# A change to a kernel

A Trainium2 kernel in Tile for eight cores. Each change is traced through the code before it is run; then its result is given, and at the end why.

## The inputs

From the reference program:

~~~python
D_MODEL = 2048
BATCH = 1
SEQ = 256
DEPTH = 1
DEC_BATCH = 1
DEC_SEQ = 512
PAST_LEN = 128
H_A = 8
DK_A = 128
DV_A = 128
W_A = H_A * DV_A
CONV_DIM = 2 * H_A * DK_A + H_A * DV_A
KCONV = 5
CHUNK = 64
H_B = 8
Q_LORA = 1536
KV_LORA = 512
D_NOPE = 128
D_ROPE = 64
DV_B = 128
W_B = H_B * DV_B
Q_BLOCK = 128
ROPE_THETA = 10000.0
EPS = 1e-6
IN_SPLITS = (CONV_DIM, W_A, H_A, H_A, H_A, H_A, Q_LORA, KV_LORA, D_ROPE, W_B, D_MODEL, D_MODEL)
N_IN = sum(IN_SPLITS)
kernel_name = 'hybrid_gdn_mla_gated_encoder'
_drawn_inputs = setup_float32
def setup_float32(seed: int = 0) -> dict:
    key = jax.random.key(0)
    ks = jax.random.split(key, 24)
    nrm = lambda k, shape, fan: jax.random.normal(k, shape, jnp.float32) * (fan ** -0.5)
    gain = lambda k, shape: 1.0 + 0.02 * jax.random.normal(k, shape, jnp.float32)
    def dt_bias(k):
        dt = jnp.exp(jax.random.uniform(k, (DEPTH, H_A), jnp.float32) * (math.log(0.1) - math.log(0.001)) + math.log(0.001))
        return dt + jnp.log(-jnp.expm1(-dt))
    def a_log(k):
        return jnp.log(jax.random.uniform(k, (DEPTH, H_A), jnp.float32, 1.0, 16.0))
    return {
        'x_prompt': jax.random.normal(ks[0], (BATCH, SEQ, D_MODEL), jnp.float32),
        'x_sample': jax.random.normal(ks[1], (DEC_BATCH, DEC_SEQ, D_MODEL), jnp.float32),
        'norm_in': gain(ks[2], (DEPTH, D_MODEL)),
        'w_in': nrm(ks[3], (DEPTH, D_MODEL, N_IN), D_MODEL),
        'conv_w': nrm(ks[4], (DEPTH, KCONV, CONV_DIM), KCONV),
        'a_log_f': a_log(ks[5]),
        'dt_bias_f': dt_bias(ks[6]),
        'a_log_b': a_log(ks[7]),
        'dt_bias_b': dt_bias(ks[8]),
        'o_norm_a': gain(ks[9], (DEPTH, DV_A)),
        'q_a_norm': gain(ks[10], (DEPTH, Q_LORA)),
        'w_q_b': nrm(ks[11], (DEPTH, Q_LORA, H_B * (D_NOPE + D_ROPE)), Q_LORA),
        'kv_a_norm': gain(ks[12], (DEPTH, KV_LORA)),
        'w_kv_b': nrm(ks[13], (DEPTH, KV_LORA, H_B * (D_NOPE + DV_B)), KV_LORA),
        'w_pa': nrm(ks[14], (DEPTH, W_A, D_MODEL), W_A),
        'w_pb': nrm(ks[15], (DEPTH, W_B, D_MODEL), W_B),
        'w_out': nrm(ks[16], (DEPTH, D_MODEL, D_MODEL), D_MODEL),
        'norm_f': gain(ks[17], (D_MODEL,)),
    }
def setup_float32(seed=0):
    import zlib
    import numpy as np
    out = dict(_drawn_inputs(seed))
    spreads = {}
    factors = {'norm_in': 5.514, 'o_norm_a': 28.193, 'q_a_norm': 8.0, 'kv_a_norm': 8.0, 'norm_f': 7.974}
    for name, (base, spread) in spreads.items():
        noise = np.random.default_rng([zlib.crc32(name.encode()), seed]).standard_normal(out[name].shape)
        drawn = base * np.exp(spread * noise) if base else spread * noise
        out[name] = __import__('jax').numpy.asarray(drawn.astype(out[name].dtype))
    for name, factor in factors.items():
        out[name] = (out[name] * factor).astype(out[name].dtype)
    return out
def setup_inputs():
    return {k: jnp.asarray(v).astype(jnp.bfloat16) for k, v in setup_float32(0).items()}
~~~

## The kernel

This version passes the check below.

~~~python
from contextlib import ExitStack
import ml_dtypes
import numpy as np
from concourse import bass, mybir
from concourse.libnrt import PhysicalAddress, get_dma_mask_from_physical, logical_to_physical_core_id
BF = mybir.dt.bfloat16
F32 = mybir.dt.float32
AF = mybir.ActivationFunctionType
ALU = mybir.AluOpType
AX = mybir.AxisListType.X
ET = mybir.EngineType
GROUP = [list(range(8))]
EPS = 1e-6
NT = 6
ALL = ("core_a", "core_b", "hbm")
SEGS = ((0, 256), (256, 512))
def input_shard_spec():
    return {
        "w_q_b": (None, None, ALL),
        "w_kv_b": (None, None, ALL),
        "w_pa": (None, None, ALL),
        "w_pb": (None, None, ALL),
        "w_out": (None, None, ALL),
        "a_log_f": (None, ALL),
        "a_log_b": (None, ALL),
        "dt_bias_f": (None, ALL),
        "dt_bias_b": (None, ALL),
        "norm_f": (ALL,),
    }
def _consts():
    i = np.arange(128)
    tri = np.stack([(i[:, None] <= i[None, :]), (i[:, None] >= i[None, :])]).astype(np.float32)
    lv = []
    for b in (1, 2, 4, 8, 16, 32, 64):
        j, c = i[:, None], i[None, :]
        same = (j // (2 * b)) == (c // (2 * b))
        f = same & ((j // b) % 2 == 0) & ((c // b) % 2 == 1)
        lv.append(np.stack([f, f.T]))
    lv = np.stack(lv).astype(np.float32)
    pos = np.concatenate([np.arange(256), np.arange(512)]).astype(np.float32)
    inv = (10000.0 ** (-np.arange(0, 64, 2, dtype=np.float32) / 64)).astype(np.float32)
    ang = pos[:, None] * inv[None, :]
    cs = np.stack([np.cos(ang), np.sin(ang)]).astype(np.float32)
    cs = cs.reshape(2, 6, 128, 32).transpose(2, 0, 1, 3).copy()
    return tri, lv, cs
def kernel(tc, ins, outs):
    nc = tc.nc
    with ExitStack() as es:
        pid = nc.partition_id()
        R = es.enter_context(tc.sbuf_pool(name="R", bufs=1))
        C = es.enter_context(tc.sbuf_pool(name="c", bufs=1))
        W = es.enter_context(tc.sbuf_pool(name="wk", bufs=1))
        RO = es.enter_context(tc.sbuf_pool(name="rot", bufs=2))
        PS = es.enter_context(tc.psum_pool(name="ps", bufs=3))
        es.enter_context(tc.manual_schedule(engines={ET.PE, ET.Activation, ET.DVE, ET.SP}))
        _body(tc, nc, ins, outs, pid, R, C, W, RO, PS)
def _body(tc, nc, ins, outs, pid, R, C, W, RO, PS):
    bf = ml_dtypes.bfloat16
    tri_np, lv_np, cs_np = _consts()
    cb = np.concatenate([np.eye(128, dtype=np.float32), lv_np.transpose(2, 0, 1, 3).reshape(128, 14 * 128),
                         tri_np.transpose(1, 0, 2).reshape(128, 256),
                         (tri_np.transpose(1, 0, 2).reshape(128, 256) - 1) * 30000], axis=1)
    cb_d = nc.inline_tensor(cb.astype(bf))
    cf_d = nc.inline_tensor(np.concatenate([tri_np.transpose(1, 0, 2).reshape(128, 256), cs_np.reshape(128, 384)], axis=1).copy())
    w_in = ins["w_in"][0]
    V, S, G, T, SY = nc.vector, nc.scalar, nc.gpsimd, nc.tensor, nc.sync
    K = 1024
    def psum(tag, shape, dt=F32, bufs=3):
        return PS.tile(shape, dt, tag=tag, name=tag, bufs=bufs)
    zer = C.tile([128, 512], BF, name="zer")
    G.memset(zer[:], 0.0)
    xs = R.tile([96, 2048], BF, offset=68 * K, name="xs")
    SY.dma_start(out=xs[0:32, :], in_=ins["x_prompt"][0, bass.ds(pid * 32, 32), :])
    SY.dma_start(out=xs[32:96, :], in_=ins["x_sample"][0, bass.ds(pid * 64, 64), :])
    cbt = C.tile([128, 128 + 1792 + 512], BF, name="cbt")
    SY.dma_start(out=cbt[:, 0:128], in_=cb_d[:, 0:128])
    ginb = C.tile([128, 16], BF, name="ginb")
    SY.dma_start(out=ginb[:], in_=ins["norm_in"].rearrange("o (k p) -> p (o k)", p=128))
    ident = cbt[:, 0:128]
    lv = cbt[:, 128:1920].rearrange("p (l d c) -> p l d c", l=7, d=2)
    trib = cbt[:, 1920:2176].rearrange("p (d c) -> p d c", d=2)
    mneg = cbt[:, 2176:2432].rearrange("p (d c) -> p d c", d=2)
    gin = C.tile([128, 16], F32, name="gin")
    def load_w(slot, off, cols=128):
        wt = R.tile([128, 16, cols], BF, offset=(24 + 4 * slot) * K, name=f"w{off}")
        SY.dma_start(out=wt[:], in_=w_in[:, bass.ds(pid * cols + off, cols)].rearrange("(k p) c -> p k c", p=128))
        return wt
    O_A, O_Q, O_R, O_GA, O_GB, O_MA, O_MB = 4096, 4128, 6176, 3072, 6240, 7264, 9312
    wk = load_w(0, 1024)
    ones = C.tile([128, 128], BF, name="ones")
    G.memset(ones[:], 1.0)
    onesf = C.tile([128, 128], F32, name="onesf")
    G.memset(onesf[:], 1.0)
    pidg = nc.gpsimd.partition_id()
    raws = []
    for s in range(3):
        rw = [R.tile([128, n + 4], BF, offset=108 * K + s * 1600 + sg * 544, name=f"raw{s}{sg}") for sg, (_, n) in enumerate(SEGS)]
        for sg, (_, n) in enumerate(SEGS):
            G.memset(rw[sg][:, 0:2], 0.0)
            G.memset(rw[sg][:, n + 2:n + 4], 0.0)
        raws.append(rw)
    xg = [R.tile([128, 8, 4, 96], BF, offset=6 * K * j, name=f"xg{j}") for j in range(4)]
    ss = C.tile([96, 2], F32, name="ss")
    rs = C.tile([96, 1], F32, name="rs")
    def xn(sg, k):
        return xg[k // 4][:, :, k % 4, 0:32] if sg == 0 else xg[k // 4][:, :, k % 4, 32:96]
    mhalf = C.tile([128, 16], F32, name="mhalf")
    G.memset(mhalf[:], -0.5)
    def rsqrt(out, in_, bias):
        if bias:
            G.tensor_scalar(out=out, in0=in_, scalar1=bias, scalar2=1.0, op0=ALU.add, op1=ALU.mult)
            in_ = out
        n = int(np.prod(out.shape[1:]))
        mh = mhalf[0:out.shape[0], 0:n]
        if len(out.shape) == 3:
            mh = mh.rearrange("p (a b) -> p a b", a=out.shape[1])
        G.tensor_tensor(out=out, in0=in_, in1=mh, op=ALU.pow)
    R2048 = float(np.sqrt(2048.0))
    warm = C.tile([128, 1], F32, name="warm")
    S.activation(out=warm[:], in_=zer[:, 0:1], func=AF.Exp)
    junk = [R.tile([96, 1024], BF, offset=(60 + 2 * j) * K, name=f"junk{j}") for j in range(2)]
    S.activation(out=junk[0][:], in_=xs[:, 0:1024], func=AF.Square, scale=1.0 / R2048, accum_out=ss[:, 0:1])
    V.tensor_tensor_reduce(out=junk[1][:], in0=xs[:, 1024:2048], in1=xs[:, 1024:2048], scale=1.0 / 2048, scalar=0.0,
                           op0=ALU.mult, op1=ALU.add, accum_out=ss[:, 1:2])
    V.scalar_tensor_tensor(out=rs[:], in0=ss[:, 0:1], scalar=EPS, in1=ss[:, 1:2], op0=ALU.add, op1=ALU.add)
    rsqrt(rs[:], rs[:], 0.0)
    V.tensor_copy(out=gin[:], in_=ginb[:])
    xsend = [R.tile([128, 4, 96], BF, offset=64 * K + 768 * j, name=f"xsend{j}") for j in range(4)]
    with tc.collective(replica_groups=GROUP, shared_outs=[x[:] for x in xg], sems=4) as cc:
        def xscale(j):
            V.tensor_scalar(out=xs[:, j * 512:(j + 1) * 512], in0=xs[:, j * 512:(j + 1) * 512], scalar1=rs[:], scalar2=None, op0=ALU.mult)
        pts = {}
        def xtr(j):
            pts[j] = psum("gd", [128, 4, 96], BF)
            for kk in range(4):
                T.transpose(pts[j][:, kk, :], xs[:, (4 * j + kk) * 128:(4 * j + kk + 1) * 128], ident[0:96, 0:96])
        xscale(0)
        xscale(1)
        xtr(0)
        for j in range(4):
            if j < 3:
                xtr(j + 1)
            pt = pts[j]
            for kk in range(2):
                k = 4 * j + kk
                S.activation(out=xsend[j][:, kk, :], in_=pt[:, kk, :], func=AF.Copy, scale=gin[:, k:k + 1])
            V.tensor_tensor(out=xsend[j][:, 2:4, :], in0=pt[:, 2:4, :],
                            in1=gin[:, 4 * j + 2:4 * j + 4].unsqueeze(2).broadcast_to((128, 2, 96)), op=ALU.mult)
            if j < 2:
                xscale(j + 2)
            if j == 3:
                gate = R.tile([128, 2], BF, offset=28 * K, name="gate")
                V.tensor_copy(out=gate[:], in_=xsend[3][:, 2, 0:2])
            inc = cc.remote_dma_broadcast_einops(xg[j][:].rearrange("p r k t -> p r (k t)"), xsend[j][:].rearrange("p k t -> p (k t)"),
                                                 remote_sem=cc.sems[j], repeat="R p f -> S p R f")
            cc.wait_inc(cc.sems[j], inc, acquire=[xg[j][:]])
    wq_a = R.tile([128, 16, 128], BF, offset=28 * K, name="wq_a")
    for h in range(2):
        SY.dma_start(out=wq_a[:, 8 * h:8 * h + 8, :],
                     in_=w_in[h * 1024:h * 1024 + 1024, bass.ds(pid * 128, 128)].rearrange("(k p) c -> p k c", p=128))
    cw = C.tile([128, 3, 5], BF, name="cw")
    cwf = C.tile([128, 3, 5], F32, name="cwf")
    for s in (1, 0, 2):
        SY.dma_start(out=cw[:, s, :], in_=ins["conv_w"][0][:, bass.ds(pid * 128 + s * 1024, 128)].rearrange("k c -> c k"))
    wabr = C.tile([128, 16, 96], BF, name="wabr")
    SY.dma_start(out=wabr[:, :, 0:64], in_=w_in[:, O_R:O_R + 64].rearrange("(k p) c -> p k c", p=128))
    SY.dma_start(out=wabr[:, :, 64:96], in_=w_in[:, O_A:O_A + 32].rearrange("(k p) c -> p k c", p=128))
    wv = load_w(2, 2048)
    wlat = load_w(3, O_Q, 256)
    SY.dma_start(out=cbt[:, 128:], in_=cb_d[:, 128:])
    cft = C.tile([128, 640], F32, name="cft")
    SY.dma_start(out=cft[:], in_=cf_d[:, :])
    tri = cft[:, 0:256].rearrange("p (d c) -> p d c", d=2)
    cs = cft[:, 256:640].rearrange("p (a t c) -> p a t c", a=2, t=NT)
    hp = C.tile([128, 4], F32, name="hp")
    hpb = C.tile([128, 4], BF, name="hpb")
    for n, k in enumerate(("a_log_f", "a_log_b", "dt_bias_f", "dt_bias_b")):
        SY.dma_start(out=hpb[:, n:n + 1], in_=ins[k].broadcast_to((128, 1)))
    onab = C.tile([128, 1], BF, name="onab")
    SY.dma_start(out=onab[:], in_=ins["o_norm_a"].rearrange("o p -> p o"))
    lgain = C.tile([128, 16], BF, name="lgain")
    SY.dma_start(out=lgain[:, 0:12], in_=ins["q_a_norm"].rearrange("o (k p) -> p (o k)", p=128))
    SY.dma_start(out=lgain[:, 12:16], in_=ins["kv_a_norm"].rearrange("o (k p) -> p (o k)", p=128))
    lg2 = C.tile([128, 2], F32, name="lg2")
    def project(wt, evac, c0=0, segs=(0, 1)):
        for sg in segs:
            n = SEGS[sg][1]
            pp = psum("acc", [128, n])
            for k in range(16):
                T.matmul(pp[:], lhsT=wt[:, k, c0:c0 + 128], rhs=xn(sg, k), start=(k == 0), stop=(k == 15))
                if k % 4 == 3:
                    if k == 15:
                        evac(pp, sg)
                    yield 4 * n / 1950.0
    def run(gen):
        for _ in gen:
            pass
    chan = [W.tile([128, 768], BF, name=f"ch{s}") for s in range(3)]
    caccs = {}
    def ev_conv(s):
        def ev(pp, sg):
            t0, n = SEGS[sg]
            raw = raws[s][sg]
            S.activation(out=raw[:, 2:n + 2], in_=pp[:], func=AF.Copy)
            if sg == 0:
                caccs[s] = R.tile([128, 768], F32, offset=(105 if s == 0 else 102) * K, name=f"cacc{s}")
            acc = caccs[s]
            V.tensor_scalar(out=acc[:, t0:t0 + n], in0=raw[:, 0:n], scalar1=cwf[:, s, 0:1], scalar2=None, op0=ALU.mult)
            for k in range(1, 5):
                V.scalar_tensor_tensor(out=acc[:, t0:t0 + n], in0=raw[:, k:k + n], scalar=cwf[:, s, k:k + 1],
                                       in1=acc[:, t0:t0 + n], op0=ALU.mult, op1=ALU.add)
        return ev
    def silu(s):
        acc = caccs[s]
        th = RO.tile([128, 768], BF, name="th", bufs=1)
        S.activation(out=th[:], in_=acc[:], func=AF.Tanh, scale=0.5)
        V.scalar_tensor_tensor(out=chan[s][:], in0=th[:], scalar=1.0, in1=acc[:], op0=ALU.add, op1=ALU.mult)
    ktok = W.tile([128, NT, 128], BF, name="ktok")
    qtok = W.tile([128, NT, 128], BF, name="qtok")
    vtok = W.tile([128, NT, 128], BF, name="vtok")
    kT = W.tile([128, 768], BF, name="kT")
    qT = W.tile([128, 768], BF, name="qT")
    def l2_a(s):
        sq = RO.tile([128, 768], BF, name="sq")
        V.tensor_tensor(out=sq[:], in0=chan[s][:], in1=chan[s][:], op=ALU.mult)
        return sq
    def l2_b(s, sq):
        pp = psum("gd", [128, NT])
        for t in range(NT):
            T.matmul(pp[:, t:t + 1], lhsT=sq[:, t * 128:(t + 1) * 128], rhs=ones[:, 0:1], start=True, stop=True)
        nss = W.tile([128, NT], F32, name=f"nss{s}")
        nrs = W.tile([128, NT], F32, name=f"nrs{s}")
        m = 128.0 if s == 0 else 1.0
        V.tensor_scalar(out=nss[:], in0=pp[:], scalar1=m, scalar2=4 * EPS * m, op0=ALU.mult, op1=ALU.add)
        rsqrt(nrs[:], nss[:], 0.0)
        pt = psum("gd", [128, NT, 128], BF)
        for t in range(NT):
            T.transpose(pt[:, t, :], chan[s][:, t * 128:(t + 1) * 128], ident)
        return pt, nrs
    def l2_c(s, pt, nrs):
        V.tensor_tensor(out=(qtok, ktok)[s][:], in0=pt[:], in1=nrs[:].unsqueeze(2).broadcast_to((128, NT, 128)), op=ALU.mult)
    def l2_d(s):
        src, dst = (qtok, ktok)[s], (qT, kT)[s]
        pt = psum("gd", [128, 768], BF)
        for t in range(NT):
            T.transpose(pt[:, t * 128:(t + 1) * 128], src[:, t, :], ident)
        S.activation(out=dst[:], in_=pt[:], func=AF.Copy)
    acc4 = {sg: psum("acc", [128, n]) for sg, (_, n) in enumerate(SEGS)}
    V.tensor_copy(out=cwf[:], in_=cw[:])
    for j in range(4):
        for sg in range(2):
            for k in range(4 * j, 4 * j + 4):
                T.matmul(acc4[sg][:], lhsT=wk[:, k, :], rhs=xn(sg, k), start=(k == 0), stop=(k == 15))
            if j == 3:
                ev_conv(1)(acc4[sg], sg)
    LW = 2 * 768 + 24
    lat_t = {}
    sg_t = [W.tile([128, 768], BF, name=f"sg{i}") for i in range(2)]
    gm = [W.tile([128, 768], BF, name=f"gm{m}") for m in range(4)]
    tail = {}
    def allgather(dst, src, pat="R p f -> S p R f"):
        with tc.collective(replica_groups=GROUP, shared_outs=[dst], sems=1) as cc:
            (recv,) = cc.sems
            inc = cc.remote_dma_broadcast_einops(dst, src, remote_sem=recv, repeat=pat)
            cc.wait_inc(recv, inc, acquire=[dst])
    def f_lat():
        lsendf = R.tile([128, LW // 2], F32, offset=96 * K, name="lsend")
        lsend = lsendf[:].bitcast(BF)
        sqs = [RO.tile([128, 768], BF, name="sq") for m in range(2)]
        for m in range(2):
            def ev(pp, sg, m=m):
                t0, n = SEGS[sg]
                V.tensor_scalar(out=lsend[:, m * 768 + t0:m * 768 + t0 + n], in0=pp[:], scalar1=lg2[:, m:m + 1], scalar2=None, op0=ALU.mult)
                S.activation(out=sqs[m][:, t0:t0 + n], in_=pp[:], func=AF.Square)
            yield from project(wlat, ev, c0=m * 128)
        yield 0.5
        st = psum("acc", [128, NT, 2])
        for t in range(NT):
            for m in range(2):
                T.matmul(st[:, t, m:m + 1], lhsT=sqs[m][:, t * 128:(t + 1) * 128], rhs=ones[:, 0:1], start=True, stop=True)
        V.tensor_copy(out=lsendf[:, 768:LW // 2], in_=st[:].rearrange("p t m -> p (t m)"))
        latgf = R.tile([128, 8, LW // 2], F32, offset=56 * K, name="latg")
        allgather(latgf[:], lsendf[:])
        lat_t["f"] = latgf
        yield 0.4
    wgm = []
    def f_gates():
        wgm.append(load_w(2, O_MB, 256))
        for i, wt in enumerate((wga, wgb)):
            def ev(pp, sg, i=i):
                t0, n = SEGS[sg]
                th = RO.tile([128, 512], BF, name="thg")
                S.activation(out=th[:, 0:n], in_=pp[:], func=AF.Tanh, scale=0.5)
                V.scalar_tensor_tensor(out=sg_t[i][:, t0:t0 + n], in0=th[:, 0:n], scalar=1.0, in1=pp[:], op0=ALU.add, op1=ALU.mult)
            yield from project(wt, ev)
            if i == 0:
                V.tensor_scalar(out=sg_t[0][:], in0=sg_t[0][:], scalar1=ona[:], scalar2=None, op0=ALU.mult)
    def f_gm():
        wgm.append(load_w(0, O_MA, 256))
        for m in range(4):
            def ev(pp, sg, m=m):
                t0, n = SEGS[sg]
                S.activation(out=gm[m][:, t0:t0 + n], in_=pp[:], func=AF.Tanh, scale=0.5)
                V.tensor_scalar(out=gm[m][:, t0:t0 + n], in0=gm[m][:, t0:t0 + n], scalar1=0.5, scalar2=0.5, op0=ALU.mult, op1=ALU.add)
            yield from project(wgm[m // 2], ev, c0=(m % 2) * 128)
    att = {}
    def att_head():
        latgf = lat_t["f"]
        latg = latgf[:].rearrange("p r f -> p (r f)").bitcast(BF).rearrange("p (r f) -> p r f", r=8)
        lst = latgf[:, :, 768:LW // 2]
        lss = W.tile([128, 2, NT], F32, name="lss")
        l2 = W.tile([128, 2, 12], F32, name="l2")
        V.tensor_reduce(out=l2[:, 0, :], in_=lst[:, 0:6, :].rearrange("p r f -> p f r"), axis=AX, op=ALU.add)
        V.tensor_reduce(out=l2[:, 1, :], in_=lst[:, 6:8, :].rearrange("p r f -> p f r"), axis=AX, op=ALU.add)
        V.tensor_reduce(out=lss[:].rearrange("p a t -> p (a t)"), in_=l2[:].rearrange("p a (t m) -> p (a t) m", m=2), axis=AX, op=ALU.add)
        lrs = W.tile([128, 2, NT], F32, name="lrs")
        V.tensor_scalar(out=lss[:, 0, :], in0=lss[:, 0, :], scalar1=1.0 / 1536, scalar2=None, op0=ALU.mult)
        V.tensor_scalar(out=lss[:, 1, :], in0=lss[:, 1, :], scalar1=1.0 / 512, scalar2=None, op0=ALU.mult)
        rsqrt(lrs[:], lss[:], EPS)
        att["lrs"], att["latg"] = lrs, latg
    def f_proj():
        lrs, latg = att["lrs"], att["latg"]
        def lat(j, t):
            return latg[:, j // 2, (j % 2) * 768 + t * 128:(j % 2) * 768 + (t + 1) * 128]
        qt = R.tile([128, NT, 256], BF, offset=87 * K, name="qt")
        kt = R.tile([128, NT, 256], BF, offset=90 * K, name="kt")
        vt = R.tile([128, NT, 128], BF, offset=93 * K, name="vt")
        G.memset(qt[:, :, 192:256], 0.0)
        G.memset(kt[:, :, 192:256], 0.0)
        qpe = R.tile([128, NT, 64], F32, offset=96768, name="qpe")
        for t in range(NT):
            pk = psum("acc", [128, 256])
            for j in range(4):
                T.matmul(pk[:], lhsT=lat(12 + j, t), rhs=wkv[:, j, :], start=(j == 0), stop=(j == 3))
            S.activation(out=kt[:, t, 0:128], in_=pk[:, 0:128], func=AF.Copy, scale=lrs[:, 1, t:t + 1])
            V.tensor_scalar(out=vt[:, t, :], in0=pk[:, 128:256], scalar1=lrs[:, 1, t:t + 1], scalar2=None, op0=ALU.mult)
            yield 0.55
            pq = psum("acc", [128, 192])
            for j in range(12):
                T.matmul(pq[:], lhsT=lat(j, t), rhs=wq[:, j, :], start=(j == 0), stop=(j == 11))
                if j == 5:
                    yield 0.6
            S.activation(out=qt[:, t, 0:128], in_=pq[:, 0:128], func=AF.Copy, scale=lrs[:, 0, t:t + 1])
            V.tensor_scalar(out=qpe[:, t, :], in0=pq[:, 128:192], scalar1=lrs[:, 0, t:t + 1], scalar2=None, op0=ALU.mult)
            yield 0.6
        wp = {}
        for nm in ("w_pb", "w_pa"):
            wp[nm] = R.tile([128, 8, 256], BF, offset=(56 + 4 * len(wp)) * K, name=nm)
            SY.dma_start(out=wp[nm][:], in_=ins[nm][0].rearrange("(k p) c -> p k c", p=128))
        wo = R.tile([128, 16, 256], BF, offset=64 * K, name="wo")
        SY.dma_start(out=wo[:], in_=ins["w_out"][0].rearrange("(k p) c -> p k c", p=128))
        gf = W.tile([128, 256], BF, name="gf")
        SY.dma_start(out=gf[:], in_=ins["norm_f"].rearrange("(o c) -> o c", o=1).broadcast_to((128, 256)))
        tail.update(wp=wp, wo=wo, gf=gf)
        yield 0.01
        for src, dst in ((abr[:, :, 0:64], kt), (qpe, qt)):
            t1, t2 = src[:, :, 0:32], src[:, :, 32:64]
            a = RO.tile([128, NT, 32], F32, name="ra", bufs=1)
            b = RO.tile([128, NT, 32], F32, name="rb", bufs=1)
            G.tensor_tensor(out=a[:], in0=t1, in1=cs[:, 0], op=ALU.mult)
            G.tensor_tensor(out=b[:], in0=t2, in1=cs[:, 1], op=ALU.mult)
            G.tensor_tensor(out=dst[:, :, 128:160], in0=a[:], in1=b[:], op=ALU.subtract)
            a2 = RO.tile([128, NT, 32], F32, name="ra2", bufs=1)
            b2 = RO.tile([128, NT, 32], F32, name="rb2", bufs=1)
            e2 = G if dst is kt else V
            e2.tensor_tensor(out=a2[:], in0=t1, in1=cs[:, 1], op=ALU.mult)
            e2.tensor_tensor(out=b2[:], in0=t2, in1=cs[:, 0], op=ALU.mult)
            e2.tensor_tensor(out=dst[:, :, 160:192], in0=a2[:], in1=b2[:], op=ALU.add)
        tr = {}
        for n, (nm, src, c0) in enumerate((("k", kt, 0), ("kp", kt, 128), ("q", qt, 0), ("qp", qt, 128))):
            pt = psum("acc", [128, 768], BF)
            for t in range(NT):
                T.transpose(pt[:, t * 128:(t + 1) * 128], src[:, t, c0:c0 + 128], ident)
            dst = R.tile([128, 768], BF, offset=96 * K + 1536 * n, name=f"T{nm}")
            if n % 2 == 0:
                V.tensor_copy(out=dst[:], in_=pt[:])
            else:
                S.activation(out=dst[:], in_=pt[:], func=AF.Copy)
            tr[nm] = dst
            yield 0.45
        att.update(tr=tr, vt=vt)
    def f_soft():
        tr, vt = att["tr"], att["vt"]
        ob = W.tile([128, 768], BF, name="ob")
        sc = float(192 ** -0.5)
        st = {}
        def scores(t):
            k0, nk = (0, 2) if t < 2 else (2, 4)
            ksl = slice(k0 * 128, (k0 + nk) * 128)
            qsl = slice(t * 128, (t + 1) * 128)
            pp = psum("acc", [128, nk * 128])
            T.matmul(pp[:], lhsT=tr["q"][:, qsl], rhs=tr["k"][:, ksl], start=True, stop=False)
            T.matmul(pp[:], lhsT=tr["qp"][:, qsl], rhs=tr["kp"][:, ksl], start=False, stop=True)
            mx = RO.tile([128, 1], F32, name="mx")
            V.reduce_max(out=mx[:], in_=pp[:], axis=AX)
            V.tensor_scalar(out=mx[:], in0=mx[:], scalar1=-sc, scalar2=None, op0=ALU.mult)
            pb = RO.tile([128, 512], BF, name="pb")
            sm = RO.tile([128, 1], F32, name="sm")
            S.activation(out=pb[:, 0:nk * 128], in_=pp[:], func=AF.Exp, scale=sc, bias=mx[:], accum_out=sm[:])
            V.reciprocal(out=sm[:], in_=sm[:])
            V.tensor_scalar(out=pb[:, 0:nk * 128], in0=pb[:, 0:nk * 128], scalar1=sm[:], scalar2=None, op0=ALU.mult)
            st[t] = (k0, nk, pb)
        def ptrans(t):
            k0, nk, pb = st[t]
            pt = psum("acc", [128, nk * 128], BF)
            for k in range(nk):
                T.transpose(pt[:, k * 128:(k + 1) * 128], pb[:, k * 128:(k + 1) * 128], ident)
            pT = RO.tile([128, 512], BF, name="pT")
            S.activation(out=pT[:, 0:nk * 128], in_=pt[:], func=AF.Copy)
            st[t] = (k0, nk, pT)
        def pv(t):
            k0, nk, pT = st[t]
            qsl = slice(t * 128, (t + 1) * 128)
            po = psum("acc", [128, 128])
            for k in range(nk):
                T.matmul(po[:], lhsT=vt[:, k0 + k, :], rhs=pT[:, k * 128:(k + 1) * 128], start=(k == 0), stop=(k == nk - 1))
            V.scalar_tensor_tensor(out=ob[:, qsl], in0=po[:], scalar=0.5, in1=sg_t[1][:, qsl], op0=ALU.mult, op1=ALU.mult)
        for i in range(NT + 2):
            if i < NT:
                scores(i)
                yield 0.5
            if 0 <= i - 1 < NT:
                ptrans(i - 1)
                yield 0.3
            if 0 <= i - 2 < NT:
                pv(i - 2)
                yield 0.3
        obg = R.tile([128, 8, 768], BF, offset=80 * K + 512, name="obg")
        allgather(obg[:], ob[:])
        tail["obg"] = obg
    def f_mix(a, m, ratio):
        debt = 0.0
        for c in a:
            yield c
            debt += c * ratio
            while debt > 0:
                c = next(m, None)
                if c is None:
                    break
                debt -= c
                yield c
    def chain():
        yield from f_lat()
        yield from f_gates()
        att_head()
        g = f_gm()
        for _ in range(3):
            yield next(g)
        yield from f_mix(f_proj(), g, 0.15)
        yield from f_mix(f_soft(), g, 1.5)
        yield from g
    filler = chain()
    fstate = [0.0]
    def fill(us):
        fstate[0] += us
        while fstate[0] > 0:
            c = next(filler, None)
            if c is None:
                fstate[0] = 0.0
                return
            fstate[0] -= c
    wga = load_w(0, O_GA)
    def stepped(gen, at):
        for i, _ in enumerate(gen):
            if i in at:
                at[i]()
    sq, nt = {}, {}
    def silu_sq(s):
        silu(s)
        sq[s] = l2_a(s)
    asend = R.tile([96, 100], F32, offset=72 * K, name="asend")
    G.memset(asend[:, 64:68], 0.0)
    def abr_own():
        pp = psum("acc", [96, 96])
        for k in range(16):
            T.matmul(pp[:], lhsT=xsend[k // 4][:, k % 4, :], rhs=wabr[:, k, :], start=(k == 0), stop=(k == 15))
        S.activation(out=asend[:, 0:64], in_=pp[:, 0:64], func=AF.Copy)
        S.activation(out=asend[:, 68:100], in_=pp[:, 64:96], func=AF.Copy)
    stepped(project(wq_a, ev_conv(0)), {5: lambda: silu_sq(1), 6: abr_own})
    araw = R.tile([96, 8, 100], F32, offset=73 * K, name="araw")
    allgather(araw[:], asend[:])
    G.tensor_copy(out=araw[:, :, 64:68], in_=araw[:, :, 68:100].rearrange("p r (f h) -> p r f h", f=4)[:, :, :, bass.ds(pidg, 1)].rearrange("p r f o -> p r (f o)"))
    abr = W.tile([128, NT, 68], F32, name="abr")
    for a in range(4):
        SY.dma_start(out=abr[32 * a:32 * a + 32, 0:2, :], in_=araw[0:32, a:8:4, 0:68])
    for a in range(2):
        SY.dma_start(out=abr[64 * a:64 * a + 64, 2:6, :], in_=araw[32:96, a:8:2, 0:68])
    stepped(project(wv, ev_conv(2)), {4: lambda: nt.update(k=l2_b(1, sq[1])), 5: lambda: l2_c(1, *nt["k"]),
                                      6: lambda: silu_sq(0)})
    wgb = load_w(1, O_GB)
    V.tensor_copy(out=lg2[:], in_=lgain[:, bass.ds(pid * 2, 2)])
    wq = R.tile([128, 12, 192], BF, offset=80 * K + 512, name="wq")
    SY.dma_start(out=wq[:], in_=ins["w_q_b"][0].rearrange("(k p) c -> p k c", p=128))
    wkv = R.tile([128, 4, 256], BF, offset=85 * K, name="wkv")
    SY.dma_start(out=wkv[:], in_=ins["w_kv_b"][0].rearrange("(k p) c -> p k c", p=128))
    V.tensor_copy(out=hp[:], in_=hpb[:])
    ona = C.tile([128, 1], F32, name="ona")
    V.tensor_scalar(out=ona[:], in0=onab[:], scalar1=0.5, scalar2=None, op0=ALU.mult)
    beta = W.tile([128, 2, NT], F32, name="beta")
    S.activation(out=beta[:], in_=abr[:, :, 66:68].rearrange("p t d -> p d t"), func=AF.Tanh, scale=0.5)
    V.tensor_scalar(out=beta[:], in0=beta[:], scalar1=0.5, scalar2=0.5, op0=ALU.mult, op1=ALU.add)
    xgt = W.tile([128, 2, NT], F32, name="xgt")
    sp = W.tile([128, 2, NT], F32, name="sp")
    for d in range(2):
        V.tensor_scalar(out=xgt[:, d, :], in0=abr[:, :, 64 + d], scalar1=hp[:, 2 + d:3 + d], scalar2=None, op0=ALU.add)
    nal = W.tile([128, 2], F32, name="nal")
    S.activation(out=nal[:], in_=hp[:, 0:2], func=AF.Exp)
    S.activation(out=sp[:], in_=xgt[:], func=AF.Abs)
    S.activation(out=sp[:], in_=sp[:], func=AF.Exp, scale=-1.0)
    S.activation(out=sp[:], in_=sp[:], func=AF.Ln, bias=1.0)
    fill(1.0)
    nt["q"] = l2_b(0, sq[0])
    l2_d(1)
    fill(1.0)
    l2_c(0, *nt["q"])
    V.scalar_tensor_tensor(out=xgt[:], in0=xgt[:], scalar=0.0, in1=sp[:], op0=ALU.max, op1=ALU.add)
    g = W.tile([128, 2, NT], F32, name="g")
    for d in range(2):
        V.tensor_scalar(out=g[:, d, :], in0=xgt[:, d, :], scalar1=nal[:, d:d + 1], scalar2=-1.0, op0=ALU.mult, op1=ALU.mult)
    ghb = W.tile([128, 2, NT], BF, name="ghb")
    glb = W.tile([128, 2, NT], BF, name="glb")
    V.tensor_copy(out=ghb[:], in_=g[:])
    V.tensor_tensor(out=glb[:], in0=g[:], in1=ghb[:], op=ALU.subtract)
    silu(2)
    fill(1.5)
    pc = psum("gd", [128, 24])
    for d in range(2):
        T.matmul(pc[:, d * 6:d * 6 + 6], lhsT=tri[:, d, :], rhs=g[:, d, :], start=True, stop=True)
    T.matmul(pc[:, 12:24], lhsT=onesf[:], rhs=g[:].rearrange("p d t -> p (d t)"), start=True, stop=True)
    gc = W.tile([128, 24], F32, name="gc")
    V.tensor_copy(out=gc[:], in_=pc[:])
    egc = W.tile([128, 24], F32, name="egc")
    S.activation(out=egc[:], in_=gc[:], func=AF.Exp)
    kd = W.tile([128, 12], F32, name="kd")
    V.tensor_tensor(out=kd[:], in0=gc[:, 12:24], in1=gc[:, 0:12], op=ALU.subtract)
    S.activation(out=kd[:], in_=kd[:], func=AF.Exp)
    fill(1.0)
    l2_d(0)
    fill(1.0)
    pt = psum("gd", [128, 768], BF)
    for t in range(NT):
        T.transpose(pt[:, t * 128:(t + 1) * 128], chan[2][:, t * 128:(t + 1) * 128], ident)
    S.activation(out=vtok[:].rearrange("p t c -> p (t c)"), in_=pt[:], func=AF.Copy, scale=0.5)
    pgs = [psum("ot", [128, 2, 128], bufs=2), psum("ot", [128, 4, 128], bufs=2)]
    TP = ((0, 2), (2, 4))
    for (t0, n), pg in zip(TP, pgs):
        for u in range(n):
            sl = slice((t0 + u) * 128, (t0 + u + 1) * 128)
            T.matmul(pg[:, u, :], lhsT=kT[:, sl], rhs=kT[:, sl], start=True, stop=True)
    E, qe, AT, aT, ke, kdec = {}, {}, {}, {}, {}, {}
    for d in range(2):
        E[d] = R.tile([128, 6, 128], BF, offset=44 * K + 1536 * d, name=f"E{d}")
        AT[d] = R.tile([128, 6, 128], BF, offset=47 * K + 1536 * d, name=f"AT{d}")
        aT[d] = R.tile([128, 6, 128], BF, offset=50 * K + 1536 * d, name=f"aT{d}")
        ke[d] = R.tile([128, 6, 128], BF, offset=53 * K + 1536 * d, name=f"ke{d}")
        qe[d] = R.tile([128, 6, 128], BF, offset=123 * K + 1536 * d, name=f"qe{d}")
        kdec[d] = R.tile([128, 6, 128], BF, offset=126 * K + 1536 * d, name=f"kdec{d}")
        dif = RO.tile([128, 6, 128], F32, name="dif", bufs=1)
        er = RO.tile([128, 6, 128], BF, name="er", bufs=1)
        for h in range(2):
            pr = psum("gd", [128, 3, 128])
            for u in range(3):
                for n, gg in enumerate((ghb, glb)):
                    T.matmul(pr[:, u, :], lhsT=gg[:, d, h * 3 + u:h * 3 + u + 1].broadcast_to((128, 128)), rhs=trib[:, d, :], start=(n == 0), stop=(n == 1))
            for u in range(3):
                t = h * 3 + u
                V.scalar_tensor_tensor(out=dif[:, t, :], in0=pr[:, u, :], scalar=gc[:, d * 6 + t:d * 6 + t + 1], in1=mneg[:, d, :],
                                       op0=ALU.subtract, op1=ALU.add)
            S.activation(out=er[:, h * 3:h * 3 + 3, :], in_=pr[:], func=AF.Exp)
            fill(1.0)
        S.activation(out=E[d][:], in_=dif[:], func=AF.Exp)
        (V, G)[d].tensor_tensor(out=AT[d][:], in0=E[d][:], in1=beta[:, d, :].unsqueeze(2).broadcast_to((128, 6, 128)), op=ALU.mult)
        G.tensor_tensor(out=qe[d][:].rearrange("p t c -> p (t c)"), in0=er[:].rearrange("p t c -> p (t c)"), in1=qT[:], op=ALU.mult)
    def masked(l, d, eng):
        bt = RO.tile([128, 6, 128], BF, name=f"bt{d}")
        eng.tensor_tensor(out=bt[:], in0=AT[d][:], in1=lv[:, l, d, :].unsqueeze(1).broadcast_to((128, 6, 128)), op=ALU.mult)
        return bt
    def half(ap, b, par):
        return ap.rearrange("p t (n two b) -> p t n two b", two=2, b=b)[:, :, :, par, :]
    U, Tm = {}, {}
    for d in range(2):
        for (t0, n), pg in zip(TP, pgs):
            V.tensor_tensor(out=AT[d][:, t0:t0 + n, :], in0=pg[:], in1=AT[d][:, t0:t0 + n, :], op=ALU.mult)
        bt = masked(0, d, V)
        U[d] = R.tile([128, 6, 128], BF, offset=114 * K + 1536 * d, name=f"U{d}")
        V.tensor_tensor(out=U[d][:], in0=ident.unsqueeze(1).broadcast_to((128, 6, 128)), in1=bt[:], op=ALU.subtract)
        fill(1.5)
        pt = psum("gd", [128, 6, 128], BF)
        for u in range(6):
            T.transpose(pt[:, u, :], U[d][:, u, :], ident)
        Tm[d] = R.tile([128, 6, 128], BF, offset=117 * K + 1536 * d, name=f"Tm{d}")
        S.activation(out=Tm[d][:], in_=pt[:], func=AF.Copy)
    bts = {(1, d): masked(1, d, (V, G)[d]) for d in range(2)}
    for t0, n in TP:
        pq = psum("gd", [128, n, 128])
        for u in range(n):
            sl = slice((t0 + u) * 128, (t0 + u + 1) * 128)
            T.matmul(pq[:, u, :], lhsT=kT[:, sl], rhs=qT[:, sl], start=True, stop=True)
        for d in range(2):
            V.tensor_tensor(out=aT[d][:, t0:t0 + n, :], in0=pq[:], in1=E[d][:, t0:t0 + n, :], op=ALU.mult)
    fill(2.0)
    for l in range(1, 7):
        b = 2 ** l
        X = {}
        for d in range(2):
            ev, od = (0, 1) if d == 0 else (1, 0)
            X[d] = RO.tile([128, 6, 128], BF, name=f"X{d}")
            G.memset(half(X[d][:], b, od), 0.0)
            px = psum("gd", [128, 6, 64])
            for u in range(6):
                T.matmul(px[:, u, :], lhsT=bts[l, d][:, u, :], rhs=half(Tm[d][:], b, ev)[:, u], start=True, stop=True)
            S.activation(out=half(X[d][:], b, ev), in_=px[:].rearrange("p t (n b) -> p t n b", b=b), func=AF.Copy)
            if l < 6:
                bts[l + 1, d] = masked(l + 1, d, (V, G)[d])
        if l < 5:
            dst, col = ((ke, egc), (kdec, kd))[(l - 1) // 2]
            d = (l - 1) % 2
            for t in range(NT):
                S.activation(out=dst[d][:, t, :], in_=ktok[:, t, :], func=AF.Copy, scale=col[:, d * 6 + t:d * 6 + t + 1])
        fill(1.2)
        if l < 6:
            for d in range(2):
                ev, od = (0, 1) if d == 0 else (1, 0)
                pw = psum("gd", [128, 6, 64])
                for u in range(6):
                    T.matmul(pw[:, u, :], lhsT=U[d][:, u, :], rhs=half(X[d][:], b, ev)[:, u], start=True, stop=True)
                V.tensor_tensor(out=half(Tm[d][:], b, ev), in0=half(Tm[d][:], b, ev), in1=pw[:].rearrange("p t (n b) -> p t n b", b=b), op=ALU.subtract)
        for d in range(2):
            ev, od = (0, 1) if d == 0 else (1, 0)
            pu = psum("gd", [128, 6, 64])
            for u in range(6):
                T.matmul(pu[:, u, :], lhsT=X[d][:, u, :], rhs=half(U[d][:], b, od)[:, u], start=True, stop=True)
            V.tensor_tensor(out=half(U[d][:], b, od), in0=half(U[d][:], b, od), in1=pu[:].rearrange("p t (n b) -> p t n b", b=b), op=ALU.subtract)
        fill(1.2)
    nwT = {}
    for d in range(2):
        nwT[d] = R.tile([128, 6, 128], BF, offset=120 * K + 1536 * d, name=f"nwT{d}")
        for h in range(2):
            pw = psum("gd", [128, 3, 128])
            for u in range(3):
                T.matmul(pw[:, u, :], lhsT=ke[d][:, h * 3 + u, :], rhs=U[d][:, h * 3 + u, :], start=True, stop=True)
            S.activation(out=nwT[d][:, h * 3:h * 3 + 3, :], in_=pw[:], func=AF.Copy, scale=-1.0)
        fill(0.5)
    oa = W.tile([128, 768], BF, name="oa")
    oP = [psum("ot", [128, 2, 128], bufs=2), psum("ot", [128, 4, 128], bufs=2)]
    for sg, (_, n) in enumerate(SEGS):
        T.matmul(oP[sg][:].rearrange("p t c -> p (t c)"), lhsT=zer[:, 0:128], rhs=zer[:, 0:n], start=True, stop=False)
    chains = [(0, 0, [0, 1]), (0, 1, [1, 0]), (1, 0, [2, 3, 4, 5]), (1, 1, [5, 4, 3, 2])]
    state = {}
    oss = W.tile([128, NT], F32, name="oss")
    ors = W.tile([128, NT], F32, name="ors")
    R128 = float(np.sqrt(128.0))
    def o_norm1(sg):
        t0, n = SEGS[sg]
        for t in range(t0 // 128, (t0 + n) // 128):
            junk = RO.tile([128, 128], BF, name="junko")
            S.activation(out=junk[:], in_=oP[sg][:, t - t0 // 128, :], func=AF.Square, scale=1.0 / R128, accum_out=oss[:, t:t + 1])
        c = slice(t0 // 128, (t0 + n) // 128)
        rsqrt(ors[:, c], oss[:, c], EPS)
        on = R.tile([128, n], BF, offset=102 * K + 1536 * sg, name=f"on{sg}")
        V.tensor_tensor(out=on[:].rearrange("p (t c) -> p t c", c=128), in0=oP[sg][:],
                        in1=ors[:, c].unsqueeze(2).broadcast_to((128, n // 128, 128)), op=ALU.mult)
        return on
    def o_norm2(sg, on):
        t0, n = SEGS[sg]
        pp = psum("gd", [128, n], BF)
        for u in range(n // 128):
            T.transpose(pp[:, u * 128:(u + 1) * 128], on[:, u * 128:(u + 1) * 128], ident)
        V.tensor_tensor(out=oa[:, t0:t0 + n], in0=pp[:], in1=sg_t[0][:, t0:t0 + n], op=ALU.mult)
    for step in range(4):
        act = [(ci,) + c for ci, c in enumerate(chains) if step < len(c[2])]
        vns = {}
        for ci, sg, d, tiles in act:
            t = tiles[step]
            Sb = state.get(ci)
            pv = psum("gd", [128, 128])
            T.matmul(pv[:], lhsT=U[d][:, t, :], rhs=vtok[:, t, :], start=True, stop=Sb is None)
            if Sb is not None:
                T.matmul(pv[:], lhsT=nwT[d][:, t, :], rhs=Sb[:], start=False, stop=True)
            vn = RO.tile([128, 128], BF, name=f"vn{ci}")
            S.activation(out=vn[:], in_=pv[:], func=AF.Copy, scale=beta[:, d, t:t + 1])
            vns[ci] = vn
        fill(0.6)
        for ci, sg, d, tiles in act:
            t = tiles[step]
            td = d * 6 + t
            Sb = state.get(ci)
            if step + 1 < len(tiles):
                pS = psum("gd", [128, 128])
                T.matmul(pS[:], lhsT=kdec[d][:, t, :], rhs=vns[ci][:], start=True, stop=True)
                Sn = RO.tile([128, 128], BF, name=f"S{ci}")
                if Sb is None:
                    V.tensor_copy(out=Sn[:], in_=pS[:])
                else:
                    V.scalar_tensor_tensor(out=Sn[:], in0=Sb[:], scalar=egc[:, 12 + td:13 + td], in1=pS[:], op0=ALU.mult, op1=ALU.add)
                state[ci] = Sn
            oo = oP[sg][:, t - 2 * sg, :]
            last = step + 1 == len(tiles)
            T.matmul(oo, lhsT=aT[d][:, t, :], rhs=vns[ci][:], start=False, stop=False)
            if Sb is not None:
                T.matmul(oo, lhsT=qe[d][:, t, :], rhs=Sb[:], start=False, stop=last and d == 1)
        fill(0.6)
        if step == 1:
            onp = o_norm1(0)
        if step == 2:
            o_norm2(0, onp)
    ons = o_norm1(1)
    fill(3.5)
    o_norm2(1, ons)
    oag = R.tile([128, 8, 768], BF, offset=44 * K, name="oag")
    allgather(oag[:], oa[:])
    fill(1000.0)
    obg, wp, wo, gf = tail["obg"], tail["wp"], tail["wo"], tail["gf"]
    def final(i):
        fss = W.tile([128, 2], F32, name=f"fss{i}")
        V.tensor_reduce(out=fss[:], in_=fins[i][:, :, :, 128].rearrange("p r t -> p t r"), axis=AX, op=ALU.add)
        V.tensor_tensor(out=fss[:], in0=fss[:], in1=pays[i][:, :, 128], op=ALU.add)
        V.tensor_scalar(out=fss[:], in0=fss[:], scalar1=1.0 / 2048, scalar2=None, op0=ALU.mult)
        rsqrt(fss[:], fss[:], EPS)
        finb = fins[i][:].rearrange("p r t c -> p (r t c)").bitcast(BF).rearrange("p (r t c) -> p r t c", r=7, t=2)
        payb = pays[i][:].rearrange("p t c -> p (t c)").bitcast(BF).rearrange("p (t c) -> p t c", t=2)
        for u in range(2):
            t = 2 * i + u
            yo = R.tile([128, 8, 256], BF, offset=(44 + 4 * (t % 3)) * K, name=f"yo{t}")
            if u == 0:
                V.tensor_scalar(out=yo[:, 0, :], in0=payb[:, u, 0:256], scalar1=fss[:, u:u + 1], scalar2=None, op0=ALU.mult)
                V.tensor_scalar(out=yo[:, 1:8, :], in0=finb[:, :, u, 0:256], scalar1=fss[:, u:u + 1], scalar2=None, op0=ALU.mult)
            else:
                S.activation(out=yo[:, 0, :], in_=payb[:, u, 0:256], func=AF.Copy, scale=fss[:, u:u + 1])
                S.activation(out=yo[:, 1:8, :], in_=finb[:, :, u, 0:256], func=AF.Copy, scale=fss[:, u:u + 1])
            dst = outs[0][0, t * 128:(t + 1) * 128, :] if t < 2 else outs[1][0, (t - 2) * 128:(t - 1) * 128, :]
            SY.dma_start(out=dst, in_=yo[:].rearrange("p r c -> p (r c)"))
    mb = R.tile([128, 2, 768], BF, offset=29 * K, name="mb")
    for m in range(2):
        for (t0, n) in SEGS:
            pp = psum("acc", [128, n])
            for k in range(8):
                T.matmul(pp[:], lhsT=wp["w_pb"][:, k, m * 128:(m + 1) * 128], rhs=obg[:, k, t0:t0 + n], start=(k == 0), stop=(k == 7))
            V.tensor_tensor(out=mb[:, m, t0:t0 + n], in0=pp[:], in1=gm[m][:, t0:t0 + n], op=ALU.mult)
    xr = R.tile([128, NT, 256], BF, offset=32 * K, name="xr")
    SY.dma_start(out=xr[:, 0:2, :], in_=ins["x_prompt"][0, :, bass.ds(pid * 256, 256)].rearrange("(t p) c -> p t c", p=128))
    SY.dma_start(out=xr[:, 2:6, :], in_=ins["x_sample"][0, :, bass.ds(pid * 256, 256)].rearrange("(t p) c -> p t c", p=128))
    mgs, fins, pays = [], [], {}
    for i in range(3):
        mgs.append(R.tile([128, 8, 512], BF, offset=(103 + 8 * i) * K, name=f"mg{i}"))
        fins.append(R.tile([128, 7, 2, 129], F32, offset=i * 7232, name=f"fin{i}"))
        G.memset(fins[i][:], 0.0)
    with tc.collective(replica_groups=GROUP, shared_outs=[x[:] for x in mgs + fins], sems=6) as cc:
        for i in range(3):
            sl = slice(i * 256, (i + 1) * 256)
            ms = R.tile([128, 2, 256], BF, offset=26 * K + 1024 * i, name=f"ms{i}")
            for m in range(2):
                pp = psum("acc", [128, 256])
                for k in range(8):
                    T.matmul(pp[:], lhsT=wp["w_pa"][:, k, m * 128:(m + 1) * 128], rhs=oag[:, k, sl], start=(k == 0), stop=(k == 7))
                tm = R.tile([128, 256], F32, offset=(95 + m) * K, name=f"tm{i}{m}")
                V.tensor_tensor(out=tm[:], in0=pp[:], in1=gm[2 + m][:, sl], op=ALU.mult)
                V.tensor_tensor(out=ms[:, m, :], in0=tm[:], in1=mb[:, m, sl], op=ALU.add)
            inc = cc.remote_dma_broadcast_einops(mgs[i][:], ms[:].rearrange("p m t -> p (m t)"), remote_sem=cc.sems[i], repeat="R p f -> S p R f")
            cc.wait_inc(cc.sems[i], inc, acquire=[mgs[i][:]])
        for i in range(3):
            pay = pays[i] = R.tile([128, 2, 129], F32, offset=97 * K + 1056 * i, name=f"pay{i}")
            payb = pay[:].rearrange("p t c -> p (t c)").bitcast(BF).rearrange("p (t c) -> p t c", t=2)
            for u in range(2):
                t = 2 * i + u
                pp = psum("acc", [128, 256])
                for j in range(16):
                    c0 = (j % 2) * 256 + u * 128
                    T.matmul(pp[:], lhsT=mgs[i][:, j // 2, c0:c0 + 128], rhs=wo[:, j, :], start=(j == 0), stop=(j == 15))
                y = R.tile([128, 256], F32, offset=(93 + t % 2) * K, name=f"y{t}")
                V.tensor_tensor(out=y[:], in0=pp[:], in1=xr[:, t, :], op=ALU.add)
                V.tensor_tensor(out=payb[:, u, 0:256], in0=y[:], in1=gf[:], op=ALU.mult)
                junk2 = R.tile([128, 256], BF, offset=101 * K, name=f"junk2{t}")
                S.activation(out=junk2[:], in_=y[:], func=AF.Square, accum_out=pay[:, u, 128:129])
            for arm in tc.SwitchCoreId([ET.Pool], n=128):
                rank = arm.logical % 8
                base = arm.logical - rank
                dst = PhysicalAddress.from_phys(logical_to_physical_core_id(base, arm.node_id_4))
                if rank == 0:
                    phys = [logical_to_physical_core_id(base + r, arm.node_id_4) for r in range(1, 8)]
                    n = sum(get_dma_mask_from_physical(p, dst.phys).bit_count() for p in phys)
                    cc.wait_inc(cc.sems[3 + i], n, acquire=[fins[i][:]])
                else:
                    cc.remote_dma(fins[i][:, rank - 1], pay[:], remote_sem=cc.sems[3 + i], pid=dst.pnc, routing_id=dst.rid,
                                  dma_engine_mask=get_dma_mask_from_physical(arm.pa.phys, dst.phys))
            if i > 0:
                final(i - 1)
        final(2)
~~~

## The check

Each version is built for the chip and then run in the instruction-level simulator with its race detector on. The run must end, and the outputs must be finite and agree with the reference within bounds. A version can fail by a data race, a semaphore race, a deadlock, NaN or inf, wrong values, a read of memory that it has not written, or a refusal by the build. The simulator fills memory that was never written with NaN and refuses most reads of bytes that still belong to an earlier tile. Tile gives a tile its slot at its first write; tiles of one tag take their slots in the order in which the code first writes them, while other ready work may be reordered; a deadlock over slots is found when the kernel is built.

## Change 1, to the kernel above

~~~diff
--- before.py
+++ after.py
@@ -485,8 +485,9 @@
         SY.dma_start(out=abr[32 * a:32 * a + 32, 0:2, :], in_=araw[0:32, a:8:4, 0:68])
     for a in range(2):
         SY.dma_start(out=abr[64 * a:64 * a + 64, 2:6, :], in_=araw[32:96, a:8:2, 0:68])
-    stepped(project(wv, ev_conv(2)), {4: lambda: nt.update(k=l2_b(1, sq[1])), 5: lambda: l2_c(1, *nt["k"]),
-                                      6: lambda: silu_sq(0)})
+    stepped(project(wv, ev_conv(2)), {6: lambda: nt.update(k=l2_b(1, sq[1])), 7: lambda: silu_sq(0)})
+    fill(1.6)
+    l2_c(1, *nt["k"])
     wgb = load_w(1, O_GB)
     V.tensor_copy(out=lg2[:], in_=lgain[:, bass.ds(pid * 2, 2)])
     wq = R.tile([128, 12, 192], BF, offset=80 * K + 512, name="wq")
@@ -496,6 +497,9 @@
     V.tensor_copy(out=hp[:], in_=hpb[:])
     ona = C.tile([128, 1], F32, name="ona")
     V.tensor_scalar(out=ona[:], in0=onab[:], scalar1=0.5, scalar2=None, op0=ALU.mult)
+    fill(3.5)
+    nt["q"] = l2_b(0, sq[0])
+    l2_d(1)
     beta = W.tile([128, 2, NT], F32, name="beta")
     S.activation(out=beta[:], in_=abr[:, :, 66:68].rearrange("p t d -> p d t"), func=AF.Tanh, scale=0.5)
     V.tensor_scalar(out=beta[:], in0=beta[:], scalar1=0.5, scalar2=0.5, op0=ALU.mult, op1=ALU.add)
@@ -508,10 +512,7 @@
     S.activation(out=sp[:], in_=xgt[:], func=AF.Abs)
     S.activation(out=sp[:], in_=sp[:], func=AF.Exp, scale=-1.0)
     S.activation(out=sp[:], in_=sp[:], func=AF.Ln, bias=1.0)
-    fill(1.0)
-    nt["q"] = l2_b(0, sq[0])
-    l2_d(1)
-    fill(1.0)
+    fill(3.0)
     l2_c(0, *nt["q"])
     V.scalar_tensor_tensor(out=xgt[:], in0=xgt[:], scalar=0.0, in1=sp[:], op0=ALU.max, op1=ALU.add)
     g = W.tile([128, 2, NT], F32, name="g")
@@ -522,7 +523,7 @@
     V.tensor_copy(out=ghb[:], in_=g[:])
     V.tensor_tensor(out=glb[:], in0=g[:], in1=ghb[:], op=ALU.subtract)
     silu(2)
-    fill(1.5)
+    fill(3.0)
     pc = psum("gd", [128, 24])
     for d in range(2):
         T.matmul(pc[:, d * 6:d * 6 + 6], lhsT=tri[:, d, :], rhs=g[:, d, :], start=True, stop=True)
@@ -584,7 +585,7 @@
         bt = masked(0, d, V)
         U[d] = R.tile([128, 6, 128], BF, offset=114 * K + 1536 * d, name=f"U{d}")
         V.tensor_tensor(out=U[d][:], in0=ident.unsqueeze(1).broadcast_to((128, 6, 128)), in1=bt[:], op=ALU.subtract)
-        fill(1.5)
+        fill(3.4)
         pt = psum("gd", [128, 6, 128], BF)
         for u in range(6):
             T.transpose(pt[:, u, :], U[d][:, u, :], ident)
@@ -627,11 +628,12 @@
                 V.tensor_tensor(out=half(Tm[d][:], b, ev), in0=half(Tm[d][:], b, ev), in1=pw[:].rearrange("p t (n b) -> p t n b", b=b), op=ALU.subtract)
         for d in range(2):
             ev, od = (0, 1) if d == 0 else (1, 0)
-            pu = psum("gd", [128, 6, 64])
+            pu = psum("ot", [128, 6, 64], bufs=2)
             for u in range(6):
                 T.matmul(pu[:, u, :], lhsT=X[d][:, u, :], rhs=half(U[d][:], b, od)[:, u], start=True, stop=True)
             V.tensor_tensor(out=half(U[d][:], b, od), in0=half(U[d][:], b, od), in1=pu[:].rearrange("p t (n b) -> p t n b", b=b), op=ALU.subtract)
         fill(1.2)
+    fill(1.5)
     nwT = {}
     for d in range(2):
         nwT[d] = R.tile([128, 6, 128], BF, offset=120 * K + 1536 * d, name=f"nwT{d}")
@@ -657,6 +659,9 @@
             S.activation(out=junk[:], in_=oP[sg][:, t - t0 // 128, :], func=AF.Square, scale=1.0 / R128, accum_out=oss[:, t:t + 1])
         c = slice(t0 // 128, (t0 + n) // 128)
         rsqrt(ors[:, c], oss[:, c], EPS)
+    def o_norm1b(sg):
+        t0, n = SEGS[sg]
+        c = slice(t0 // 128, (t0 + n) // 128)
         on = R.tile([128, n], BF, offset=102 * K + 1536 * sg, name=f"on{sg}")
         V.tensor_tensor(out=on[:].rearrange("p (t c) -> p t c", c=128), in0=oP[sg][:],
                         in1=ors[:, c].unsqueeze(2).broadcast_to((128, n // 128, 128)), op=ALU.mult)
@@ -680,7 +685,7 @@
             vn = RO.tile([128, 128], BF, name=f"vn{ci}")
             S.activation(out=vn[:], in_=pv[:], func=AF.Copy, scale=beta[:, d, t:t + 1])
             vns[ci] = vn
-        fill(0.6)
+        fill(0.9)
         for ci, sg, d, tiles in act:
             t = tiles[step]
             td = d * 6 + t
@@ -699,13 +704,15 @@
             T.matmul(oo, lhsT=aT[d][:, t, :], rhs=vns[ci][:], start=False, stop=False)
             if Sb is not None:
                 T.matmul(oo, lhsT=qe[d][:, t, :], rhs=Sb[:], start=False, stop=last and d == 1)
-        fill(0.6)
+        fill(0.9)
         if step == 1:
-            onp = o_norm1(0)
+            o_norm1(0)
         if step == 2:
-            o_norm2(0, onp)
-    ons = o_norm1(1)
-    fill(3.5)
+            o_norm2(0, o_norm1b(0))
+    o_norm1(1)
+    fill(2.8)
+    ons = o_norm1b(1)
+    fill(1.5)
     o_norm2(1, ons)
     oag = R.tile([128, 8, 768], BF, offset=44 * K, name="oag")
     allgather(oag[:], oa[:])
~~~

### Trace

1. The hunks in order.
 - wv projection: `l2_b(1)` moves from index 4 to 6 and `silu_sq(0)` from 6 to 7. A new `fill(1.6)` comes next, then `l2_c(1, ...)`, all before `wgb = load_w(1, O_GB)`. Tags "gd", "acc", "sq" and "th" are touched.
 - After `ona`: a new `fill(3.5)`, with `l2_b(0)` and `l2_d(1)` moved ahead of `beta`.
 - After `sp`: the fills become one `fill(3.0)`; after `silu(2)`, 3.0; in the U loop, 3.4.
 - Doubling loop: `pu` moves from "gd" to "ot" with bufs=2; `fill(1.5)` follows the loop.
 - `o_norm1` is split into `o_norm1` (sums, rsqrt) and `o_norm1b` (the `on` product).
 - Step loop fills 0.9; the tail is split into fills of 2.8 and 1.5.

2. The moved calls in the wv projection. `project` yields at k = 3, 7, 11, 15 of each of two segments, so the indices are 0 to 7 and both 6 and 7 exist. Does `nt["k"]` exist before `l2_c`? Index 6 sets it. Does `silu_sq(0)` at index 7 still find its accumulator? `cacc0` is at 105K to 108K, while `cacc2`, written at index 3, is at 102K to 105K; the two are disjoint. `cacc1`, also at 102K, was consumed by `silu(1)` during the wq_a projection. This place closes.

3. "gd" slots there. `l2_b(1)` takes one slot for `pp`, released by the `nss` read, and one for `pt`, held until `l2_c(1)`. The filler allocates only "acc" tiles. `l2_b(0)` then takes two more and `l2_d(1)` a third tile, whose reader is the copy into `kT`. At most two long-lived tiles stand in three slots, and each reader comes without needing a later slot. This closes.

4. The new `fill(1.6)`. Before the change the first `fill` came after `V.tensor_copy(out=lg2[:], in_=lgain[:, bass.ds(pid * 2, 2)])`. Now a fill stands in front of that line. What does the filler run in 1.6 units, and does any of it read a name written later?
 - `fstate[0]` starts at 0.0 and becomes 1.6. `chain()` enters `f_lat`, whose first work is `project(wlat, ev, c0=0)` on segment 0, n = 256.
 - Each yield costs 4 * 256 / 1950 = 0.52513.
 - Next 1 (k = 3): 1.07487 remains. Next 2 (k = 7): 0.54974. Next 3 (k = 11): 0.02462.
 - 0.02462 is above 0, so the loop calls `next` a fourth time. At k = 15 the code does `evac(pp, sg)` before it yields. The remainder is then -0.50051 and the fill stops.
 So the evacuation of m = 0, segment 0 is emitted within this fill.

5. What that evacuation reads. `ev` does `V.tensor_scalar(out=lsend[:, ...], in0=pp[:], scalar1=lg2[:, m:m + 1], ...)`, with m = 0, so it reads `lg2[:, 0:1]`. Who writes `lg2` earlier? `lg2 = C.tile([128, 2], F32, name="lg2")` only declares it; the printed DMAs write `lgain`, not `lg2`. The only write is the copy after `wgb = load_w(1, O_GB)`, three statements later in the text. Could scheduling turn the two round? Both are on VectorE in program order under `manual_schedule` naming DVE, and dependencies follow the code's order: the read precedes the write, which makes a write-after-read edge, never the needed one. The Trainium skill's VectorE page describes a pointer scalar as a [P, 1] operand read per partition, so all 128 bytes groups of column 0 are really consumed. The tile has no slot or data at that moment. The suspicion stands: a read of never-written memory, on every schedule and every core.

6. Other names in reach of that fill. `wlat` was loaded before the stepped projections. `sqs[0]` is the third "sq" tile, over two slots; it needs `sq[1]` released, and the matmuls of `l2_b(1)` already read that. `lsend` at 96K holds 780 * 4 = 3120 bytes, ending below 102K. None of these adds a fault.

7. The `fill(3.5)`. The balance is -0.50051 + 3.5 = 2.99949. Segment 1 costs 4 * 512 / 1950 = 1.05026 per yield: 1.94923, 0.89897, -0.15128. Three yields, so no evacuation there. Does `sqs[1]`, the fourth "sq" tile, wait on `sq[0]` before `l2_b(0)` reads it? It is first written in the m = 1 evacuation, later than `l2_b(0)`, so there is no slot cycle. `ona` is written before this fill and its reader, in `f_gates`, is far later.

8. `pu` in "ot". [128, 6, 64] in F32 is 1536 bytes, inside a 2 KiB bank. The two `pgs` tiles are last read by the `AT` products for d = 1, ahead of the loop. Twelve `pu` tiles alternate over two slots, each read at once by the VectorE subtraction. `oP` then takes both slots after the last `pu` reads. A matmul with start set opens each group, which the PSUM page asks for to reset the has_written state. No cycle appears.

9. The `o_norm1` split. For segment 0 `ors` columns 0 and 1 are written after step 1 and read in `o_norm1b(0)` at step 2; `oP[0]` keeps its slot until that read, and no later "ot" tile is written. Chains 0 and 1 have two tiles each, so `oP[0]` is complete at step 1. Segment 1 keeps columns 2 to 5. `on1` at 102K + 1536 takes 1024 bytes, past the filler's T tiles, which end at 102K. Nothing is found here.

10. The remaining fills only move filler work earlier; its fixed-offset tiles keep their own order and `fill(1000.0)` still drains it.

11. Weighing. The only fault found is the one in step 5, certain rather than possible, and met early: the first evacuation of `f_lat` takes `lg2` as its scalar before anything writes it. Whether the tool stops at the read itself or meets its NaN afterwards, the cause is a read of unwritten memory, and that is the forecast.

Verdict before the run: it reads memory that it has not written, or goes out of bounds (chance of passing: 3 in 100).

### Result

The version read memory that it had not written, or went out of bounds.

~~~text
concourse.bass_interp.WorkerFailure: Worker process crashed during simulation: 1 (exit code 1), 2 (exit code 1), 3 (exit code 1), 4 (exit code 1), 5 (exit code 1), 6 (exit code 1), 7 (exit code 1), 8 (exit code 1)
Worker 1 raised RuntimeError: Attempt to read data for sbuf tensor lg2_255 (id: 46) accessed memory that's uninitialized
(The other workers' errors are in this exception's `raised`, and on stderr.)
~~~

## Trying a fix

Step 5 found this fault: the message names `lg2_255`, the [128, 2] tile whose column 0 is the scalar of the m = 0 evacuation run by `fill(1.6)`. A repair that keeps `fill(1.6)` must write `lg2` before the evacuation in that fill; moving its copy up keeps the fill and `l2_c` where the change put them.

~~~diff
--- before.py
+++ after.py
@@ -487,8 +487,8 @@
         SY.dma_start(out=abr[64 * a:64 * a + 64, 2:6, :], in_=araw[32:96, a:8:2, 0:68])
     stepped(project(wv, ev_conv(2)), {6: lambda: nt.update(k=l2_b(1, sq[1])), 7: lambda: silu_sq(0)})
+    V.tensor_copy(out=lg2[:], in_=lgain[:, bass.ds(pid * 2, 2)])
     fill(1.6)
     l2_c(1, *nt["k"])
     wgb = load_w(1, O_GB)
-    V.tensor_copy(out=lg2[:], in_=lgain[:, bass.ds(pid * 2, 2)])
     wq = R.tile([128, 12, 192], BF, offset=80 * K + 512, name="wq")
     SY.dma_start(out=wq[:], in_=ins["w_q_b"][0].rearrange("(k p) c -> p k c", p=128))
~~~

The copy needs only `lgain`, loaded earlier, so `lg2` is complete before its first reader. `wgb` is first named in `f_gates`, which no fill before its load reaches. The remaining risk is a second fault hidden by the first: the larger fills bring `f_gates` and `f_proj` forward against fixed offsets such as `E` at 44K over `wgb`'s neighbours, and `pu` shares "ot". Dependencies follow program order and the slots empty in turn, so a pass is likelier than not. Chance of passing: 77 in 100.

The patched version passed the check.

The pass confirms that the copy needed to stand above the evacuation in `fill(1.6)`; the patched version was not run on a chip. The patch cures the fault: it adds the missing producer order and gives up no part of the change. The forecast's "`E` at 44K over `wgb`'s neighbours" is false: `wgb` lies at 28K to 32K and `wlat` at 36K to 44K, where `E` begins.

## Why change 1 failed

The rule that memory must be written before it is read comes from the check's statement; a read emitted first gets no producer from a later write. In the passing kernel the copy into `lg2` preceded the first `fill`, which protected this evacuation.

A chip would be harmed as well: the segment 0 latents of m = 0 would be scaled by whatever bytes lay in `lg2`. Not run on a chip.

The trace in hindsight. The forecast was right. Steps 4 and 5 decided it: 0.02462 left after three yields, a fourth resumption, and `evac` before the yield.

Step 6's "`sqs[0]` is the third "sq" tile" holds: in order of first write `sq[1]` comes first, `silu_sq(0)` writes `sq[0]` second and `sqs[0]` is third. Step 9's "`on1` at 102K + 1536 takes 1024 bytes" holds too, 512 columns of 2 bytes.

The result settles the doubt in step 11: the checker stopped at the read itself, not at a later NaN. Step 10 argued generally about the fills; the patched version keeps them and passed.

To carry over. When a call that drains a generator of deferred work is added or moved earlier, count how far its budget runs, including work done before a yield, and check that every tile read there is already written above the call or earlier in the deferred work itself.
